# A change to a kernel

A Trainium2 kernel in Tile. Each change is traced through the code before it is run; then its result is given, and at the end why.

## The inputs

From the reference program:

~~~python
D_MODEL = 1024
BATCH = 1
SEQ = 2048
DEPTH = 1
D_INNER = D_MODEL
HEAD_DIM = 64
N_HEADS = D_INNER // HEAD_DIM
N_MIXERS = 2
GRID_W = 64
NA_ROWS = 8
NA_COLS = 16
NA_QBLOCK = 16
NA_KBLOCK = NA_QBLOCK + NA_COLS
DIL_PAIRS = ((128, 1), (512, 4), (2048, 16))
N_DIL_GROUPS = len(DIL_PAIRS)
RMS_EPS = 1e-6
NEG_INF = -1e30
kernel_name = "hybrid_natten_dilated_encoder"
_drawn_inputs = setup_inputs
def setup_inputs(seed: int = 0) -> dict:
    key = jax.random.key(seed)
    ks = jax.random.split(key, 10)
    f32 = jnp.float32
    n_in_a = 4 * D_INNER
    n_in_b = (3 * N_DIL_GROUPS + 1) * D_INNER
    return {
        "x": jax.random.normal(ks[0], (BATCH, SEQ, D_MODEL), f32),
        "norm_0": 1.0 + 0.02 * jax.random.normal(ks[1], (D_MODEL,), f32),
        "w_in_0": jax.random.normal(ks[2], (D_MODEL, n_in_a), f32) * D_MODEL ** -0.5,
        "rpb_0": 0.02 * jax.random.normal(ks[3], (N_HEADS, 2 * NA_ROWS - 1, 2 * NA_COLS - 1), f32),
        "w_out_0": jax.random.normal(ks[4], (D_INNER, D_MODEL), f32) * D_INNER ** -0.5,
        "norm_1": 1.0 + 0.02 * jax.random.normal(ks[5], (D_MODEL,), f32),
        "w_in_1": jax.random.normal(ks[6], (D_MODEL, n_in_b), f32) * D_MODEL ** -0.5,
        "w_out_1": jax.random.normal(ks[7], (D_INNER, D_MODEL), f32) * D_INNER ** -0.5,
        "norm_f": 1.0 + 0.02 * jax.random.normal(ks[8], (D_MODEL,), f32),
    }
def setup_inputs(seed=0):
    import zlib
    import numpy as np
    out = dict(_drawn_inputs(seed))
    spreads = {}
    factors = {'norm_0': 8.0, 'rpb_0': 24.106, 'norm_f': 8.985}
    for name, (base, spread) in spreads.items():
        noise = np.random.default_rng([zlib.crc32(name.encode()), seed]).standard_normal(out[name].shape)
        drawn = base * np.exp(spread * noise) if base else spread * noise
        out[name] = __import__('jax').numpy.asarray(drawn.astype(out[name].dtype))
    for name, factor in factors.items():
        out[name] = (out[name] * factor).astype(out[name].dtype)
    return out
~~~

## The kernel

This version passes the check below. Parts that the changes do not touch are left out, as marked.

~~~python
from contextlib import ExitStack
import numpy as np
import concourse.bass as bass
import concourse.tile as tile
from concourse import mybir
from concourse._compat import with_exitstack
from concourse.masks import make_identity
F32 = mybir.dt.float32
F32R = mybir.dt.float32r
BF16 = mybir.dt.bfloat16
I32 = mybir.dt.int32
AF = mybir.ActivationFunctionType
OP = mybir.AluOpType
PSUM = bass.MemoryType.PSUM
DRAM = bass.MemoryType.DRAM
S, D, H, HD = 2048, 1024, 16, 64
ROWS, GW, KH, KW = 32, 64, 8, 16
NK = D // 128
NU = 4 * D // 256
NP = H // 2
RPB_ROWS, RPB_W = 26, 32
EPS = 1e-6
ROOT = (0.703952253, 2.38924456)
ROOT_K = 2 * (2 * ROOT[0]) ** 2
NF_SCALE = -2 * ROOT[0] * 0.375 * ROOT_K ** 2
NEG = -1e30
RES_BUFS, RES_EARLY = 3, 1
KEY_ROWS = [(0, 11), (4, 19), (12, 27), (20, 32)]
KEY_COLS = [(0, 24), (8, 40), (24, 56), (40, 64)]
ROW_TYPE = [0, 1, 1, 2]
COL_TYPE = [0, 1, 1, 2]
TYPE_ROWS = [(0, 11), (-4, 11), (-4, 8)]
TYPE_COLS = [(0, 24), (-8, 24), (-8, 16)]
MASK_N = [[(u1 - u0) * (v1 - v0) for v0, v1 in TYPE_COLS] for u0, u1 in TYPE_ROWS]
MASK_ALL = sum(sum(n) for n in MASK_N[:2])
LAST_ALL = sum(MASK_N[2])
KINDS = {"q": 0, "k": 4, "v": 8, "g": 12}
def mask_table():
    out = []
    for t, (u0, u1) in enumerate(TYPE_ROWS):
        T = (0, 1, 3)[t]
        for c, (v0, v1) in enumerate(TYPE_COLS):
            C = (0, 1, 3)[c]
# ... lines 44 to 51 left out
def strips(C):
    out = []
    for s in range(KEY_COLS[C][0] // 8, KEY_COLS[C][1] // 8):
        halves = [h for h in range(2) if abs(2 * C + h - s) <= 1]
        out.append((s, s - KEY_COLS[C][0] // 8, halves[0] * 64, len(halves) * 64))
    return out
@with_exitstack
def build(ctx, tc, x, xr, xt, wg, rpb, last, w_out, n0, nf, masks, out):
    nc = tc.nc
    ctx.enter_context(tc.manual_schedule())
    dram = ctx.enter_context(tc.tile_pool(name="dram", bufs=1, space=DRAM))
    qd = [dram.tile([128, S], F32, name=f"qd{p}") for p in range(NP)]
    kd = [dram.tile([128, S], F32, name=f"kd{p}") for p in range(NP)]
    sgd = [dram.tile([128, S], F32, name=f"sgd{p}") for p in range(NP)]
    vd = [dram.tile([4, S, 128], F32, name=f"vd{u}") for u in range(2)]
    ogd = [dram.tile([128, 4, NP, 128], F32, name=f"ogd{T}") for T in range(4)]
    def pool(name, bufs):
        p = ctx.enter_context(tc.tile_pool(name=name, bufs=bufs))
        return lambda shape, dt, nm: p.tile(shape, dt, name=nm, tag=name)
    one = ctx.enter_context(tc.tile_pool(name="one", bufs=1))
# ... lines 72 to 78 left out
    def vh(shape, dt, nm):
        if not vhalf:
            t = vp([128, 1024], dt, nm)
            vhalf.extend((t[:, :512], t[:, 512:]))
        return vhalf.pop(0)
# ... lines 84 to 89 left out
    def sixths():
        t = pt([128, 3072], F32R, "sixths")
        return [t[:, i * 512:i * 512 + 512] for i in range(6)]
# ... lines 93 to 95 left out
    tiny = ctx.enter_context(tc.tile_pool(name="tiny", bufs=6))
    banks = ctx.enter_context(tc.tile_pool(name="banks", bufs=8, space=PSUM))
    def bank(n, name):
        return banks.tile([128, n], F32, name=name, tag="bank")
# ... lines 100 to 104 left out
    ident = one.tile([128, 128], F32, name="ident")
    make_identity(nc, ident)
    ones = one.tile([128, 128], F32, name="ones")
    nc.vector.memset(ones, 1.0)
    onesr = one.tile([128, 128], F32R, name="onesr")
    rt = one.tile([128, 16], F32, name="rt")
    rth = one.tile([128, 8], F32, name="rth")
    g0 = one.tile([128, NK], F32, name="g0")
    accs = [one.tile([128, 512], F32, name=f"acc{i}") for i in range(2)]
    nc.scalar.dma_start(g0, n0)
    def rsqrt(y, m, n):
        h = tiny.tile([128, 8], I32, name="h")[:, :n]
        a = tiny.tile([128, 8], F32, name="a")[:, :n]
        nc.vector.tensor_scalar(h, m.bitcast(I32), 1, None, op0=OP.arith_shift_right)
        nc.vector.tensor_scalar(y.bitcast(I32), h, -1, 0x5F3759DF, op0=OP.mult, op1=OP.add)
        for _ in range(3):
            nc.vector.tensor_tensor(a, y, y, OP.mult)
            nc.vector.scalar_tensor_tensor(a, a, -0.5, m, op0=OP.mult, op1=OP.mult)
            nc.vector.scalar_tensor_tensor(y, a, 1.5, y, op0=OP.add, op1=OP.mult)
    MK = []
    def load_masks():
        MK.append(mkp([128, MASK_ALL], BF16, "mk"))
        nc.sync.dma_start(MK[0], masks)
# ... lines 128 to 131 left out
    def load_item(it):
        kind, a, b = it
        t = raws[it] = raw([128, 512], F32, "raw")
        asked_at[it] = now()
        if kind == "x":
            nc.sync.dma_start(t, xt[a * 128:(a + 1) * 128, b * 512:(b + 1) * 512])
        elif kind == "w":
            nc.sync.dma_start(t, wg[a[0], :, 512 * b:512 * b + 512])
        else:
            nc.sync.dma_start(t, w_out[a * 128:(a + 1) * 128, b * 512:(b + 1) * 512])
# ... lines 142 to 169 left out
    def square(t, half, tile_):
        c = t // 4
        if c not in rows:
            rows[c] = tiny.tile([128, 8], F32, name="ss")
        i = 2 * (t % 4) + half
        nc.scalar.activation(tile_, tile_, AF.Square, accum_out=rows[c][:, i:i + 1])
    def stats(c):
        ss = rows.pop(c)
        m = tiny.tile([128, 8], F32, name="m")[:, :4]
        nc.vector.tensor_tensor(m, ss[:, 0:8:2], ss[:, 1:8:2], OP.add)
        nc.vector.tensor_scalar(m, m, 1.0 / D, EPS, op0=OP.mult, op1=OP.add)
        rsqrt(rt[:, 4 * c:4 * c + 4], m, 4)
        if c < 2:
            nc.vector.tensor_scalar(rth[:, 4 * c:4 * c + 4], rt[:, 4 * c:4 * c + 4], 0.5, None, op0=OP.mult)
    dgs = {}
    def diagonal(c):
        dg = ev([128, 512], F32, "dg")
        for i in range(4):
            nc.vector.tensor_scalar(dg[:, i * 128:(i + 1) * 128], ident, rt[:, 4 * c + i:4 * c + i + 1], None,
                                    op0=OP.mult)
        dgs[c] = h, l = ev([128, 512], F32R, "dgh"), ev([128, 512], F32R, "dgl")
        nc.scalar.activation(h, dg, AF.Copy)
        nc.vector.tensor_tensor(l, dg, h.bitcast(F32), OP.subtract)
    def spread_rstd(c):
        p = bank(512, "prb")
        h, l = dgs.pop(c)
        nc.tensor.matmul(p, onesr, h, start=True, stop=False)
        nc.tensor.matmul(p, onesr, l, start=False, stop=True)
        rb[c] = rbp([128, 512], F32, "rb")
        if c < 2:
            nc.scalar.activation(lay("k", rb[c]), of("k", p), AF.Copy)
        else:
            nc.scalar.activation(rb[c], p, AF.Copy)
    def reorder_rstd(c):
        t = rbp([128, 512], F32, "rb")
        nc.scalar.activation(t.rearrange("p (s r c) -> p s r c", r=8, c=8),
                             rb[c].rearrange("p (r s c) -> p s r c", s=8, c=8), AF.Copy)
        rb[c] = t
    def units(k, j):
        return [KINDS[k] + j + i for i in range(2 if k == "v" else 1)]
# ... lines 210 to 213 left out
    for n, (k, j, ph, c) in enumerate(halves):
# ... lines 215 to 219 left out
    for n, (k, j, ph, c) in enumerate(halves):
# ... lines 221 to 226 left out
    AHEAD = 5
    clock = [0.0]
    runs = [0]
    def now():
        return clock[0] + 26 * runs[0]
# ... lines 232 to 237 left out
            def tiles_(a, b):
                return (a[0] // 2 * 2, a[1], b) if KINDS["v"] <= a[0] < KINDS["g"] else (*a, b)
# ... lines 240 to 246 left out
    def load_ahead():
        while state["loaded"] < min(len(items), state["used"] + AHEAD):
            load_item(items[state["loaded"]])
            state["loaded"] += 1
    quiet = [False]
    def consume(n, asked=False, turn=False):
        for _ in range(n):
            load_ahead()
            if attending[0] and not asked and not turn:
                return
            if state["used"] == len(items) or not may_use(items[state["used"]]):
                return
            if attending[0] and now() - asked_at[items[state["used"]]] < 36 and not asked:
                return
            it = items[state["used"]]
            state["used"] += 1
            use_item(it)
    def need(it):
        while it in items[state["used"]:]:
            before = state["used"]
            consume(1, True)
            assert state["used"] > before, (it, items[state["used"]])
    def of(kind, t):
        return t.rearrange("p (r c s) -> p r s c", c=8, s=8) if kind == "k" else t.rearrange("p (n s) -> p s n", s=8)
    def lay(kind, t):
        return t.rearrange("p (r s c) -> p r s c", s=8, c=8) if kind == "k" else t.rearrange("p (s n) -> p s n", s=8)
    later = []
    def store(key, lag, f):
        n = len(later)
        while n and later[n - 1][0] > clock[0] + lag:
            n -= 1
        later.insert(n, (clock[0] + lag, key, f))
    def due(n):
        clock[0] += n
        while later and later[0][0] <= clock[0]:
            later.pop(0)[2]()
    written = set()
    def must(*keys):
        assert all(k in written for k in keys), keys
        for n in range(len(later) - 1, -1, -1):
            if later[n][1] in keys:
                for _ in range(n + 1):
                    later.pop(0)[2]()
                break
    def evac(kind, hp, c, p, then):
        tmp = ev([128, 512], F32, "tmp")
        nc.vector.tensor_tensor(lay(kind, tmp), of(kind, p), lay(kind, rb[c]), OP.mult)
        then.append(lambda: give(kind, hp, c, tmp))
    def give(kind, hp, c, t, bank_=False):
        while sum(e[1][0] in "kqg" for e in later) > 1:
            later.pop(0)[2]()
        s = slice(c * 512, c * 512 + 512)
        written.add((kind, hp, c))
        to, at = (lambda o: lay(kind, o), of(kind, t)) if bank_ else (lambda o: o, t)
        if kind == "g":
            sg = ev([128, 512], F32, "sg")
            nc.scalar.activation(to(sg), at, AF.Tanh, scale=0.5)
            nc.vector.scalar_tensor_tensor(to(sg), to(sg), 1.0, at, op0=OP.add, op1=OP.mult)
            store(("g", hp, c), 12, lambda: nc.sync.dma_start(sgd[hp][:, s], sg))
            return
        if bank_:
            t = ev([128, 512], F32, kind)
            nc.scalar.activation(to(t), at, AF.Copy, scale=HD ** -0.5 if kind == "q" else 1.0)
        elif kind == "q":
            nc.scalar.activation(t, t, AF.Copy, scale=HD ** -0.5)
        store((kind, hp, c), 12, lambda: nc.sync.dma_start((qd if kind == "q" else kd)[hp][:, s], t))
    def group(w, a, c, n):
        p = bank(512, "pp")
        for k in range(NK):
            if k in (1, 4, 7):
                consume(1)
            b = 2 * a + k // 4
            cols = slice(k % 4 * 128, k % 4 * 128 + 128)
            need(("w", w, b))
            need(("x", k, c))
            nc.tensor.matmul(p, wh[w, b][:, cols], hh[k, c], start=(k == 0), stop=False)
            yield 1
            nc.tensor.matmul(p, wh[w, b][:, cols], hl[k, c], start=False, stop=False)
            yield 1
            nc.tensor.matmul(p, wl[w, b][:, cols], hh[k, c], start=False, stop=(k == NK - 1))
            if k % 4 == 3 and n == last_use["w", w]:
                freed.add((*w, b))
            yield 1
        return p
    def evac_v(u, t, p):
        v = ev([128, 512], F32, "v")
        nc.scalar.activation(v, p, AF.Copy, scale=rth[:, t:t + 1] if t < 8 else 0.5)
        dst = vd[u].rearrange("h n d -> n h d")[t * 128:t * 128 + 128]
        written.add(("v", u, t))
        store(("v", u, t), 8, lambda: nc.sync.dma_start(dst, v.rearrange("p (h d) -> p h d", h=4)))
    order7 = (1, 6, 2, 7, 5, 4, 3)
    uses = {1: ("A11", "B11"), 2: ("A12", "B21"), 3: ("S4", "B22"), 4: ("A22", "T4"),
            5: ("S1", "T1"), 6: ("S2", "T2"), 7: ("S3", "T3")}
    quarter = {"A11": 0, "A12": 1, "A21": 2, "A22": 3}
    def seven_products(us, c0, X1, also):
        seq = [(n, P) for n in range(len(us)) for P in order7]
        last = len(us) - 1
        A, F, B, U = {}, {}, {}, {}
        made = [0]
        def load_w(n, f):
            A[n, f] = raw([128, 512], F32, "raw")
            k, j = us[n]
            b = 512 * quarter[f]
            nc.sync.dma_start(A[n, f], wg[KINDS[k] + j, :, b:b + 512])
        def form(n, P):
            src = A[n, uses[P][0]]
            F[n, P] = t = wp([128, 2, 512], F32R, "f")
            nc.scalar.activation(t[:, 0], src, AF.Copy)
            nc.vector.tensor_tensor(t[:, 1], src, t[:, 0].bitcast(F32), OP.subtract)
        def sum_(n, f):
            a, b, o = {"S1": ("A21", "A22", OP.add), "S2": ("S1", "A11", OP.subtract),
                       "S3": ("A11", "A21", OP.subtract), "S4": ("A12", "S2", OP.subtract)}[f]
            A[n, f] = xp([128, 512], F32, "s") if f in ("S1", "S2") else A[n, {"S3": "A21", "S4": "A12"}[f]]
            nc.vector.tensor_tensor(A[n, f], A[n, a], A[n, b], o)
        def product(n, P):
            if P in (1, 6, 5):
                B[n, P] = bank(512, "pp")
                for Q in {1: (2,), 6: (7, 4), 5: (3,)}[P]:
                    B[n, Q] = B[n, P]
            x, t = X1[uses[P][1]], F.pop((n, P))
            for k in range(4):
                c = slice(k * 128, k * 128 + 128)
                for m in range(3):
                    nc.tensor.matmul(B[n, P], t[:, int(m == 2), c], x[k][int(m == 1)],
                                     start=P in (1, 6, 5) and k == 0 and m == 0, stop=k == 3 and m == 2,
                                     skip_group_check=True)
                    due(1)
        def keep(n):
            kind = us[n][0]
            U[n, 1] = ep([128, 512], F32, "p1")
            nc.scalar.activation(lay(kind, U[n, 1]), of(kind, B[n, 1]), AF.Copy)
        def add(n, i, P):
            kind = us[n][0]
            U[n, i] = xp([128, 512], F32, "u")
            nc.vector.tensor_tensor(lay(kind, U[n, i]), of(kind, B[n, P]), lay(kind, U[n, 1]), OP.add)
        def out_(n, a, c, P, u, then):
            kind, j = us[n]
            tmp = ev([128, 512], F32, "tmp")
            nc.vector.tensor_tensor(lay(kind, tmp), of(kind, B[n, P]), lay(kind, u), OP.add)
            if c0 == 0:
                nc.gpsimd.tensor_tensor(tmp, tmp, rb[c], OP.mult)
            then.append(lambda: give(kind, 2 * j + a, c, tmp))
        def ahead(i, lead=6):
            n, j = divmod(i, 7)
            if j == 5 and n + 2 <= last:
                for f in ("A21", "A22", "A11"):
                    load_w(n + 2, f)
            if j == 0 and n + 1 <= last:
                load_w(n + 1, "A12")
            while made[0] < len(seq) and made[0] <= i + lead:
                form(*seq[made[0]])
                made[0] += 1
            f = {0: "S1", 1: "S2", 2: "S3", 4: "S4"}.get(j)
            if f and n + 1 <= last:
                sum_(n + 1, f)
        def run():
            then = []
            for i, (n, P) in enumerate(seq):
                product(n, P)
                kind, j = us[n]
                now, then = then, []
                if P == 1:
                    keep(n)
                elif P == 6:
                    add(n, "2", 6)
                elif P == 2:
                    if c0 == 0:
                        evac(kind, 2 * j, c0, B[n, 2], then)
                    else:
                        then.append(lambda kind=kind, j=j, p=B[n, 2]: give(kind, 2 * j, c0, p, True))
                elif P == 7:
                    add(n, "3", 7)
                elif P == 5:
                    out_(n, 1, c0 + 1, 5, U[n, "3"], then)
                elif P == 4:
                    out_(n, 1, c0, 4, U[n, 1], then)
                elif P == 3:
                    out_(n, 0, c0 + 1, 3, U[n, "2"], then)
                for f in now:
                    f()
                ahead(i)
                also(n - last, i - 7 * n)
            for f in then:
                f()
        return ahead, run
    def gain(f, k):
        r = 4 * (int(f[1]) - 1) + k
        return g0[:, r:r + 1]
    def load_x(c0, f, k, to, cols=slice(0, 512)):
        r, c = int(f[1]) - 1, int(f[2]) - 1 + c0
        nc.sync.dma_start(to[:, cols], xt[(4 * r + k) * 128:(4 * r + k + 1) * 128, c * 512 + cols.start:c * 512 + cols.stop])
    def normed(f, c, k, t):
        nc.vector.scalar_tensor_tensor(t, t, gain(f, k), rb[c], op0=OP.mult, op1=OP.mult)
    def split_to(h, l, t, scale):
        if scale is None:
            nc.scalar.activation(h, t, AF.Copy)
            nc.vector.tensor_tensor(l, t, h.bitcast(F32), OP.subtract)
        else:
            nc.scalar.activation(h, t, AF.Copy, scale=scale)
            nc.vector.scalar_tensor_tensor(l, t, scale, h.bitcast(F32), op0=OP.mult, op1=OP.subtract)
    VR, W = {}, {}
    def load_v0(u, a, b, t=None, cols=slice(0, 512), by=nc.sync):
        key = u, a, b
        if key not in VR:
            VR[key] = t or raw([128, 512], F32, "raw")
        o = 512 * b
        by.dma_start(VR[key][:, cols], wg[KINDS["v"] + 2 * u + a, :, o + cols.start:o + cols.stop])
    def split_v(u, a, b, ks=(0, 1), by=None, fresh=True):
        t = VR[u, a, b].rearrange("p (k c) -> p k c", c=256)
        if ks[0] == 0 and (a == 0 if by is None else a == 1) and fresh:
            W[u, b] = wp([128, 2, 512], F32R, "wh"), wp([128, 2, 512], F32R, "wl")
        s, k = slice(a * 256, a * 256 + 256), slice(ks[0], ks[-1] + 1)
        h, l = W[u, b][0][:, k, s], W[u, b][1][:, k, s]
        if by is None:
            nc.scalar.activation(h, t[:, k], AF.Copy)
        else:
            by.tensor_copy(h, t[:, k])
        nc.vector.tensor_tensor(l, t[:, k], h.bitcast(F32), OP.subtract)
        if (a, ks[-1]) == (1, 1):
            for a in range(2):
                del VR[u, a, b]
    ps = {}
    def values_of(X1, u, ts, ks):
        for t in ts:
            if ks[0] == 0:
                ps[t] = bank(512, "pv")
        for k in ks:
            x = X1["B%d%d" % (k // 4 + 1, ts[0] // 4 % 2 + 1)][k % 4]
            h, l = W[u, k // 2][0][:, k % 2], W[u, k // 2][1][:, k % 2]
            for m, (a, b) in enumerate(((x[0], h), (x[0], l), (x[1], h))):
                for t in ts:
                    o = slice(t % 4 * 128, t % 4 * 128 + 128)
                    nc.tensor.matmul(ps[t], a[:, o], b, start=k == 0 and m == 0, stop=k == NK - 1 and m == 2)
                    due(1)
    def place_of(slot_):
        return slot_[0]([128, slot_[1]], F32R, "t")[:, :512] if isinstance(slot_, tuple) else slot_
    X2 = {}
    L2 = {}
    more_rows = {}
    def stage_one():
        us = [("k", j) for j in range(4)] + [(k, j) for j in range(4) for k in "qg"]
        X1 = {f: [(xs([128, 512], F32R, "h"), xs([128, 512], F32R, "l")) for _ in range(4)]
              for f in ("B12", "B11", "B21", "B22")}
        spot = mkp([128, 3, 512], F32, "spot")
        land = {f: [p([128, n], F32, "land")[:, :512] for _ in range(4)]
                for f, p, n in (("x22", xp, 512), ("x11", vh, 512))}
        land["x12"] = [kp([128, 960], F32, "land")[:, :512] for _ in range(2)] + [xp([128, 512], F32, "land") for _ in range(2)]
        sixth = sixths()
        land["x21"] = [spot[:, k] for k in range(3)] + [lp([128, 512], F32, "land")]
        slots = [(mp, 512)] * 8 + [(sp, 512)] * 2 + sixth[:2] + [(vh, 512)] * 4
        slots += sixth[2:] + [(mp, 512)] * 2 + [(qp, 512)] * 2
        def load(f, k):
            load_x(0, f, k, land[f][k])
        def split(f, t, k, scale=None):
            if f == "T1":
                X1.setdefault(f, []).append((xs([128, 512], F32R, "h"), xs([128, 512], F32R, "l")))
            elif f[0] == "T":
                X1.setdefault(f, []).append((place_of(slots.pop(0)), place_of(slots.pop(0))))
            split_to(*X1[f][k], t, scale and gain(scale, k))
        rows_in = {}
        def load_rows(*hs):
            for t, j in hs:
                rows_in[t, j] = mp([128, 512], F32, "row")
                nc.sync.dma_start(rows_in[t, j], xr[t * 128:t * 128 + 128, 512 * j:512 * j + 512])
        def square_rows(*hs):
            for t, j in hs:
                square(t, j, rows_in.pop((t, j)))
        def also(n, i):
            m = n + len(us) - 1
            if (m, i) == (4, 0):
                reorder_rstd(0)
# ... lines 518 to 545 left out
            if n == 0:
# ... lines 547 to 569 left out
                elif i in (4, 5):
                    for k in (0, 1) if i == 4 else (2, 3):
                        split_to(*X2["B21"][k], L2["x21"][k], None)
                    if i == 5:
                        split_v(0, 0, 2)
                        split_v(0, 1, 2)
        norms = {(-2, 3): ("x11", 0), (-2, 5): ("x11", 1), (-1, 0): ("x11", 2), (-1, 1): ("x11", 3),
                 (-1, 3): ("x21", 0), (-1, 4): ("x21", 1), (-1, 5): ("x21", 2), (-1, 6): ("x21", 3)}
        ahead, run = seven_products(us, 0, X1, also)
        parts_ = slice(0, 256), slice(256, 512)
        load_v0(0, 0, 0, cols=parts_[0], by=nc.scalar)
        load_x(0, "x11", 0, land["x11"][0], parts_[0])
        nc.scalar.activation(onesr, ones, AF.Copy)
        load_v0(0, 1, 0, cols=parts_[0])
        load_x(0, "x11", 0, land["x11"][0], parts_[1])
        load_v0(0, 0, 0, cols=parts_[1])
        load_v0(0, 1, 0, cols=parts_[1])
        load("x11", 1)
        for b in (1, 2, 3):
            for j in range(2):
# ... lines 590 to 597 left out
        halves_of = lambda c: [(4 * c + t, j) for t in range(4) for j in range(2)]
        load_rows(*halves_of(0)[:6])
        for k in range(4):
            load("x22", k)
        for k in range(NK):
            if k == 0:
                for h in range(2):
                    if h == 0:
                        split_v(0, 1, 0, (0,), nc.vector)
                    split_to(*(t[:, parts_[h]] for t in X1["B11"][0]), land["x11"][0][:, parts_[h]], gain("x11", 0))
                    if h == 0:
                        split_v(0, 0, 0, (0,), fresh=False)
                    values_of(X1, 0, (2 * h, 2 * h + 1), (0,))
                continue
            elif k == 1:
                split_v(0, 0, 0, (1,))
                split_v(0, 1, 0, (1,))
            elif k in (2, 3):
                split_v(0, 0, 1, (k - 2,))
                split_v(0, 1, 1, (k - 2,))
            elif k % 2 == 0:
                split_v(0, 0, k // 2)
                split_v(0, 1, k // 2)
            f = "x%d1" % (k // 4 + 1)
            split("B" + f[1:], land[f][k % 4], k % 4, f)
            values_of(X1, 0, (0, 1, 2, 3), (k,))
        for k in range(4):
            split("B12", land["x12"][k], k, "x12")
        square_rows(*halves_of(0)[:6])
        load_rows(*halves_of(0)[6:])
        for a, b in ((0, 0), (1, 0), (0, 1), (1, 1)):
            load_v0(1, a, b)
        values_of(X1, 0, (4, 5), range(4))
        for k in range(4):
            split("B22", land["x22"][k], k, "x22")
        square_rows(*halves_of(0)[6:])
        load_rows(*halves_of(1)[:4])
        values_of(X1, 0, (4, 5), range(4, 8))
        stats(0)
        for t in range(4):
            evac_v(0, t, ps[t])
        square_rows(*halves_of(1)[:4])
        load_rows(*halves_of(1)[4:])
        for a, b in ((0, 2), (1, 2), (0, 3), (1, 3)):
            load_v0(1, a, b, ev([128, 512], F32, "raw") if b == 3 else None)
        for b in range(4):
            values_of(X1, 0, (6, 7), (2 * b, 2 * b + 1))
            if b == 0:
                split_v(1, 0, 0)
# ... lines 647 to 649 left out
                for t in (4, 5):
                    evac_v(0, t, ps[t])
            else:
                split_v(1, 0, b)
                split_v(1, 1, b)
        for k in range(4):
            y = ev([128, 512], F32, "y")
            a, b, c = land["x11"][k], land["x12"][k], land["x22"][k]
            nc.scalar.activation(y, b, AF.Copy, scale=gain("x12", k))
            nc.vector.tensor_tensor(b, b, a, OP.subtract)
            nc.vector.scalar_tensor_tensor(c, c, gain("x22", k), y, op0=OP.mult, op1=OP.subtract)
            nc.vector.scalar_tensor_tensor(a, a, gain("x11", k), c, op0=OP.mult, op1=OP.add)
        for t in (6, 7):
            evac_v(0, t, ps[t])
        def tile_v(t, *do):
            values_of(X1, 1, (t,), range(NK))
            for f in do:
                f()
        def t4():
            for k in range(4):
                d = land["x21"][k]
                nc.vector.scalar_tensor_tensor(d, d, gain("x21", k), land["x11"][k], op0=OP.mult, op1=OP.subtract)
        def some(f, x, *ks):
            return lambda: [split(f, land[x][k], k) for k in ks]
        def slot(*is_):
            return lambda: [ahead(i, -1) for i in is_]
        def t1(*ks):
            return lambda: [split("T1", land["x12"][k], k, "x11") for k in ks]
        v = lambda t: lambda: evac_v(1, t, ps[t])
        tile_v(4, some("T2", "x11", 0, 1, 2, 3))
        tile_v(5, v(4), t4, slot(-9), some("T3", "x22", 0, 1))
        tile_v(6, v(5), some("T3", "x22", 2, 3), slot(-8, -7))
        tile_v(7, v(6), lambda: diagonal(0), some("T4", "x21", 0), slot(-6))
        tile_v(0, v(7), lambda: spread_rstd(0), some("T4", "x21", 1), lambda: diagonal(1))
        tile_v(1, v(0), lambda: spread_rstd(1), t1(0, 1, 2))
        tile_v(2, v(1), t1(3), some("T4", "x21", 2, 3))
        values_of(X1, 1, (3,), (0, 1))
        v(2)()
        ahead(-5)
        values_of(X1, 1, (3,), (2, 3))
        ahead(-4)
        ahead(-3)
        values_of(X1, 1, (3,), (4, 5))
        ahead(-2)
        values_of(X1, 1, (3,), (6, 7))
        ahead(-1)
        v(3)()
        run()
    def stage_two():
        x12, x11, x21 = L2["x12"], L2["x11"], L2["x21"]
        x22 = [xp([128, 512], F32, "land") for _ in range(4)]
        sixth = sixths()
        for k in range(4):
            load_x(2, "x22", k, x22[k])
        slots = {"T2": [(mp, 512)] * 8,
                 "T3": [(sp, 512)] * 2 + sixth[:5] + [(lp, 512)],
                 "T4": [(vh, 512)] * 4 + [(mp, 512)] * 2 + [sixth[5], (qp, 512)]}
        def also(n, i):
            if n == 0:
# ... lines 709 to 716 left out
                        f()
                if i in (1, 2, 3, 4):
                    consume(1)
                if i == 5:
                    consume(2)
                if i in (4, 5):
                    bias(0, 0, i - 4)
                if i == 3:
                    load_k(0, 0)()
                    load_q(0, 0)()
        ahead, run = seven_products(units_two, 2, X2, also)
        def pair(u, ts, *do):
            for b in range(4):
                values_of(X2, u, ts, (2 * b, 2 * b + 1))
                if b < len(do):
                    do[b]()
        def both(*fs):
            return lambda: [f() for f in fs]
        def block(f, x, *ks):
            def g():
                if f not in X2:
                    X2[f] = [(xs([128, 512], F32R, "h"), xs([128, 512], F32R, "l")) for _ in range(4)]
                for k in ks:
                    normed(f, 3, k, x[k])
                    split_to(*X2[f][k], x[k], None)
            return g
        def w(u, b):
            return lambda: [split_v(u, a, b) for a in range(2)]
        def lw(u, *bs):
            return lambda: [load_v0(u, a, b) for b in bs for a in range(2)]
        def v(u, *ts):
            return lambda: [evac_v(u, t, ps[t]) for t in ts]
        def t123(*ks):
            def g():
                for k in ks:
                    a, b, c = x11[k], x12[k], x22[k]
                    nc.vector.tensor_tensor(c, c, b, OP.subtract)
                    nc.vector.tensor_tensor(b, b, a, OP.subtract)
                    nc.vector.tensor_tensor(a, a, c, OP.add)
            return g
        def t4(*ks):
            def g():
                for k in ks:
                    nc.vector.tensor_tensor(x21[k], x21[k], x11[k], OP.subtract)
            return g
        def form(f, x, *ks):
            def g():
                for k in ks:
                    h, l = (place_of(a) for a in slots[f][2 * k:2 * k + 2])
                    X2.setdefault(f, []).append((h, l))
                    split_to(h, l, x[k], None)
            return g
        def t1(*ks):
            def g():
                for k in ks:
                    split_to(*X2["B12"][k], x12[k], None)
                X2["T1"] = X2["B12"]
            return g
        pair(0, (8, 9), both(w(0, 3), lambda: spread_rstd(3)), both(lw(1, 0), block("B12", x12, 0, 1)), block("B12", x12, 2, 3),
             block("B22", x22, 0, 1))
        pair(0, (10, 11), both(v(0, 8, 9), block("B22", x22, 2, 3)), t123(0), t123(1), lw(1, 1))
        pair(0, (12, 13), v(0, 10, 11), t123(2), t123(3), both(t4(0, 1, 2, 3), lw(1, 2)))
        pair(0, (14, 15), both(v(0, 12, 13), w(1, 0)), both(w(1, 1), lw(1, 3)), w(1, 2), w(1, 3))
        pair(1, (12,), v(0, 14, 15), form("T2", x11, 0), form("T2", x11, 1))
        pair(1, (13,), both(v(1, 12), form("T2", x11, 2)), form("T2", x11, 3))
        pair(1, (14,), both(v(1, 13), form("T3", x22, 0)), form("T3", x22, 1))
        pair(1, (15,), both(v(1, 14), lambda: ahead(-9, -1)), form("T3", x22, 2), form("T3", x22, 3))
        pair(1, (8,), both(v(1, 15), lambda: ahead(-8, -1)), t1(0), t1(1), lambda: ahead(-7, -1))
        pair(1, (9,), both(v(1, 8), t1(2)), t1(3), lambda: ahead(-6, -1), form("T4", x21, 0))
        pair(1, (10,), both(v(1, 9), form("T4", x21, 1)), form("T4", x21, 2), form("T4", x21, 3))
        pair(1, (11,), both(v(1, 10), lambda: ahead(-5)), lambda: ahead(-4), both(lambda: ahead(-3), lambda: ahead(-2)),
             both(lambda: ahead(-1), v(1, 11)))
        for k in range(4):
            hh[k, 2], hl[k, 2] = X2["B11"][k]
            hh[k, 3], hl[k, 3] = X2["B12"][k]
            hh[4 + k, 2], hl[4 + k, 2] = X2["B21"][k]
            hh[4 + k, 3], hl[4 + k, 3] = X2["B22"][k]
        run()
    def projections():
        for n, (kind, j, ph, c) in enumerate(halves):
            state["half"] = n
            w = (KINDS[kind] + j, ph)
            for a in range(2):
                if n == len(halves) - 5 and a == 0:
                    for k in range(RES_EARLY):
                        load_res(*turns_[k])
                if n == len(halves) - 1:
                    if a == 0:
                        load_og(0)
# ... lines 806 to 810 left out
                state["event"] = clock[0]
                give(kind, 2 * j + a, c, p, True)
            state["done_halves"] = n + 1
    KT, VT, QT, EM, SG, E = {}, {}, {}, {}, {}, {}
# ... lines 815 to 817 left out
    N = len(pairs)
    lastp = {T: p for p, T in order}
    def slot(T, p):
        return 7 if p == lastp[T] else p - (p > lastp[T])
    def width(C):
        return KEY_COLS[C][1] - KEY_COLS[C][0]
    def load_k(p, T):
        r0, r1 = KEY_ROWS[T]
        n = (r1 - r0) * GW
        must(*[("k", p, c) for c in range(r0 // 8, (r1 + 7) // 8)])
        def keys():
            t = kp([128, 960], F32, "kt")
            KT[p, T] = t.rearrange("p (r c) -> p r c", c=GW)
            nc.sync.dma_start(t[:, :n], kd[p][:, r0 * GW:r1 * GW])
        return keys
    def load_q(p, T):
        must(("q", p, T))
        def queries():
            QT[p, T] = qp([128, 512], F32, "q")
            nc.sync.dma_start(QT[p, T], qd[p][:, T * 512:T * 512 + 512])
        return queries
    def load_v(p, T):
        r0, r1 = KEY_ROWS[T]
        must(*[("v", p // 4, t) for t in range(r0 // 2, (r1 + 1) // 2)])
        rows = vd[p // 4][p % 4].rearrange("(k s) d -> k s d", s=8)[8 * r0:8 * r1]
        VT[p, T] = t = vp([128, 1024], F32, "vt").rearrange("p (s d) -> p s d", s=8)
        nc.sync.dma_start(t[:8 * (r1 - r0)], rows)
    def load_sg(p, T):
        must(("g", p, T))
        SG[p, T] = sp([128, 512], F32, "sgt")
        nc.sync.dma_start(SG[p, T], sgd[p][:, T * 512:T * 512 + 512])
    def load_e(p, ty, pool_=None, homes=None):
        r0, r1 = (4, 15) if ty == 0 else (0, 15)
        def rows(s):
            t = (homes[s] if homes else (pool_ or ep)([128, 512], F32, "e"))[:, :480]
            E[p, s] = t.rearrange("p (u v) -> p u v", v=32)
            nc.sync.dma_start(t[:, r0 * 32:r1 * 32], rpb[2 * p + s][:, r0 * 32:r1 * 32])
        return [lambda: rows(0), lambda: rows(1)]
    def bias(p, ty, cty):
        m0 = sum(sum(n) for n in MASK_N[:ty]) + sum(MASK_N[ty][:cty])
        (u0, u1), (v0, v1) = TYPE_ROWS[ty], TYPE_COLS[cty]
        n = MASK_N[ty][cty]
        sh = lambda a: a.rearrange("p (s u v) -> p s u v", u=u1 - u0, v=8)
        for s in range(2):
            t = mp([128, 512], F32, "em")[:, :n]
            EM[p, ty, cty, s] = t
            (nc.gpsimd if attending[0] or not s else nc.vector).tensor_tensor(
                sh(t), E[p, s][:, u0 + 4:u1 + 4, v0 + 8:v1 + 8].rearrange("p u (s v) -> p s u v", v=8), sh(MK[0][:, m0:m0 + n]), OP.add)
# ... lines 866 to 872 left out
        fs = []
        at = 0
# ... lines 875 to 880 left out
    X, PT, O, ST = {}, {}, {}, {}
    def scores(i, between=None):
# ... lines 883 to 894 left out
        ST[i] = st = tiny.tile([128, 12], F32, name="st")
        for j, (C, pst) in enumerate(got):
# ... lines 897 to 904 left out
            for s in range(2):
                o = 2 * j + s
                nc.scalar.activation(X[i, C][s], X[i, C][s], AF.Exp, bias=st[:, o:o + 1], scale=-1.0,
                                     accum_out=st[:, 4 + o:5 + o])
    def normalise(i, both=False, between=None):
        st = ST.pop(i)
        nc.vector.reciprocal(st[:, 8:12], st[:, 4:8])
        for j, C in enumerate(pairs[i][2]):
            if j and between:
                between()
            for s in range(2):
                o = 8 + 2 * j + s
                if both and j:
                    nc.scalar.activation(X[i, C][s], X[i, C][s], AF.Copy, scale=st[:, o:o + 1])
                else:
                    nc.gpsimd.tensor_scalar(X[i, C][s], X[i, C][s], st[:, o:o + 1], 1.0, op0=OP.mult, op1=OP.mult)
    def split(C):
        return [b for b in strips(C) if b[3] == 128], [b for b in strips(C) if b[3] == 64]
    def places(m):
        p, T = order[m]
        put, at = {}, [1024, 1024]
# ... lines 926 to 943 left out
        def copy(b):
            w = (512, 512, 384)[b]
            for h in range(2):
                (nc.vector.tensor_copy if h else lambda o, i_: nc.scalar.activation(o, i_, AF.Copy))(
                    t[:k, h, b * 512:b * 512 + w], banks_[b, h][:k, :w])
# ... lines 949 to 997 left out
            def keep():
                nc.sync.dma_start(ogd[T][:, :, slot(T, p)], og.rearrange("p (i q) -> p i q", i=4))
                written.add(("og", p, T))
                stored_at[p, T] = clock[0]
            def direct():
                t = lp([128, 512], F32R, "last")
                LAST[T] = h, l = t[:, :256], t[:, 256:]
                nc.scalar.activation(h, og[:, :256], AF.Copy)
                nc.vector.tensor_tensor(l, og[:, :256], h.bitcast(F32), OP.subtract)
# ... lines 1007 to 1010 left out
    def late_loads():
        for j in range(2):
            nc.sync.dma_start(accs[j], bass.AP(tensor=nf.tensor, offset=nf.offset + 512 * j,
                                               ap=[[0, 128], [1, 512]]))
            store(("nf", j), 36, lambda j=j: nc.scalar.activation(accs[j], accs[j], AF.Copy, scale=float(D) ** 0.5 * NF_SCALE))
        late["nf"] = accs
    RES, G, Y = {}, {}, {}
    tiles = S // 128
    def parts(n):
        T, i = divmod(n, 4)
        return NK - 1 if T == 3 and i < 2 else NK
    def og_ready(n):
        T = n // 4
        return all(("og", p, T) in written and clock[0] - stored_at[p, T] >= 12 for p in range(NP)
                   if slot(T, p) < parts(n))
    def whole(n):
        return parts(n) == NK or n // 4 in LAST
    def load_og(n):
        T, i = divmod(n, 4)
        must(*[("og", p, T) for p in range(NP) if slot(T, p) < parts(n)])
        G[n] = t = wp([128, NK, 128], F32, "ograw")
        nc.sync.dma_start(t[:, :parts(n)], ogd[T][:, i, :parts(n)])
    def load_res(n, j):
        RES[n, j] = rbp([128, 512], F32, "xr")
        nc.sync.dma_start(RES[n, j], x[n * 128:n * 128 + 128, 512 * j:512 * j + 512])
    def split_og(n):
        t = G[n]
        state["event"] = clock[0]
        h, l = wp([128, NK, 128], F32R, "gh"), wp([128, NK, 128], F32R, "gl")
        for j in range(2):
            s = slice(4 * j, min(4 * j + 4, parts(n)))
            nc.scalar.activation(h[:, s], t[:, s], AF.Copy)
            nc.vector.tensor_tensor(l[:, s], t[:, s], h[:, s].bitcast(F32), OP.subtract)
        G[n] = [(h[:, i], l[:, i]) for i in range(parts(n))]
        if parts(n) < NK:
            q = slice(n % 4 * 128, n % 4 * 128 + 128)
            G[n].append((LAST[n // 4][0][:, q], LAST[n // 4][1][:, q]))
    squared = [0]
    def add_rows(n, j, ps):
        xr = RES.pop((n, j))
        state["event"] = clock[0]
        if j == 0:
            Y[n] = [], tiny.tile([128, 8], F32, name="st3")
# ... lines 1054 to 1073 left out
        def square():
            nc.scalar.activation(xr, y, AF.Square, scale=0.5 ** 0.5, accum_out=st[:, j:j + 1])
            squared[0] += 1
        store(("y", n, j), 5, square)
    def finish(n):
        y, st = Y[n]
        h, r, a = st[:, 2:3], st[:, 3:4], st[:, 4:5]
        def root():
# ... lines 1082 to 1092 left out
            nc.vector.scalar_tensor_tensor(r, a, 5 / ROOT_K ** 2, r, op0=OP.add, op1=OP.mult)
        def scale():
            if n == tiles - 1:
                nc.scalar.activation(y[0], y[0], AF.Copy, scale=r)
                nc.vector.tensor_scalar(y[1], y[1], r, None, op0=OP.mult)
            else:
                for j in range(2):
                    nc.vector.scalar_tensor_tensor(y[j], y[j], r, late["nf"][j], op0=OP.mult, op1=OP.mult)
        def send():
            for j in range(2):
                (nc.scalar if n == tiles - 1 and j == 0 else nc.sync).dma_start(
                    out[n * 128:n * 128 + 128, 512 * j:512 * j + 512], y[j])
# ... lines 1105 to 1112 left out
    def run_roots(most=99):
        while roots and most and (roots[0][0] <= clock[0] or ended[0]):
            most -= 1
            _, n, root, scale, send = roots.pop(0)
            root()
            store(("y", n), 18, scale)
            store(("y", n), 36, send)
# ... lines 1120 to 1124 left out
    def rows_due():
        n = ready["split"]
        return (n < ready["loaded"] and "turn" in ready and place[n] <= ready["turn"] + 3 and now() - late["loaded_at"][n] >= 40 and whole(n) \
                and sum(1 if hasattr(g, "rearrange") else 2 for g in G.values()) <= 6)
    def split_rows():
        n = ready["split"]
        if rows_due():
            split_og(n)
            ready["split"] += 1
            return True
    def outputs():
        loaded_at = late["loaded_at"] = {0: -1e9, 1: -1e9}
        def more_rows():
            load_res(*turns_[ready["res"]])
            ready["res"] += 1
        def ahead(k, i=0):
            n = ready["loaded"]
            if n < tiles and place[n] <= k + 4 and og_ready(n):
                load_og(n)
                loaded_at[n] = now()
                ready["loaded"] += 1
            if ready["res"] < min(squared[0] + RES_BUFS, k + 3, len(turns_)):
                more_rows()
            n = ready["split"]
            ready["turn"] = k
            if ended[0] and n < ready["loaded"] and place[n] <= k + 2 and now() - loaded_at[n] >= 28 and whole(n):
                split_og(n)
                ready["split"] += 1
# ... lines 1153 to 1187 left out
    first = 16
# ... lines 1189 to 1198 left out
    def feed(n, calm=0):
        credit[0] += n
        while credit[0] > 0 or credit[0] > -calm_debt and clock[0] - state["event"] < calm:
# ... lines 1202 to 1213 left out
            due(got)
    def later_loads(fs, lag, step):
        for k, f in enumerate(fs):
            store(("load",), lag + k * step, f)
    def all_loads():
        while any(e[1][0] == "load" for e in later):
            later.pop(0)[2]()
    def next_sums(m):
        return next((n for n in range(m + 1, cycles) if order[n][1] < 2), None)
# ... lines 1223 to 1237 left out
    def tables(m, *ctys):
        p, T = order[m]
        for cty in ctys:
            bias(p, ROW_TYPE[T], cty)
# ... lines 1242 to 1245 left out
    for m in range(cycles + 1):
# ... lines 1247 to 1276 left out
        sums = next_sums(m) == m + 1
        if m:
            turns(m - 1)
            first_sums = m + 2 if m + 2 in pair_steps else m + 1 if sums and m + 1 not in pair_steps else None
            if first_sums:
                after = tiny.tile([128, 12], F32, name="st")
# ... lines 1283 to 1311 left out
def kernel(**inputs):
# ... lines 1313 to 1325 left out
    last, at = [], MASK_ALL
# ... lines 1327 to 1347 left out
    args = [nc.dram_tensor(f"in_{n}_dram", a.shape, mybir.dt.from_np(a.dtype), kind="ExternalInput").ap()
            for n, a in arrays.items()]
    args.append(nc.dram_tensor("out_0_dram", (S, D), F32, kind="ExternalOutput").ap())
# ... lines 1351 to 1356 left out
~~~

## The check

Each version is built for the chip and then run in the instruction-level simulator with its race detector on. The run must end, and the outputs must be finite and agree with the reference within bounds. A version can fail by a data race, a semaphore race, a deadlock, NaN or inf, wrong values, a read of memory that it has not written, or a refusal by the build. The simulator fills memory that was never written with NaN and refuses most reads of bytes that still belong to an earlier tile. Tile gives a tile its slot at its first write; tiles of one tag take their slots in the order in which the code first writes them, while other ready work may be reordered; a deadlock over slots is found when the kernel is built.

## Change 1, to the kernel above

~~~diff
--- before.py
+++ after.py
@@ -466,18 +466,27 @@
             for a in range(2):
                 del VR[u, a, b]
     ps = {}
-    def values_of(X1, u, ts, ks):
-        for t in ts:
-            if ks[0] == 0:
+    def two_halves(pa, pb, As, Bs, first, last):
+        for ph in range(2):
+            for i, ((a, am), (b, bm)) in enumerate(zip(As, Bs)):
+                for p, w, m, r in ((pa, a, am, 64 * ph), (pb, b, bm, 64 - 64 * ph)):
+                    nc.tensor.matmul(p, w[r:r + 64], m[r:r + 64], start=first and ph == 0 and i == 0,
+                                     stop=last and ph == 1 and i == len(As) - 1, skip_group_check=True)
+                    due(0.5)
+    def values_of(X1, u, ts, ks, grain=24):
+        if ks[0] == 0:
+            for t in ts:
                 ps[t] = bank(512, "pv")
+        todo = []
         for k in ks:
             x = X1["B%d%d" % (k // 4 + 1, ts[0] // 4 % 2 + 1)][k % 4]
             h, l = W[u, k // 2][0][:, k % 2], W[u, k // 2][1][:, k % 2]
-            for m, (a, b) in enumerate(((x[0], h), (x[0], l), (x[1], h))):
-                for t in ts:
-                    o = slice(t % 4 * 128, t % 4 * 128 + 128)
-                    nc.tensor.matmul(ps[t], a[:, o], b, start=k == 0 and m == 0, stop=k == NK - 1 and m == 2)
-                    due(1)
+            todo += [(x[0], h), (x[0], l), (x[1], h)]
+        for g in range(0, len(todo), grain):
+            for t in ts[::2]:
+                o = [slice(i % 4 * 128, i % 4 * 128 + 128) for i in (t, t + 1)]
+                two_halves(ps[t], ps[t + 1], *([(a[:, c], b) for a, b in todo[g:g + grain]] for c in o),
+                           first=ks[0] == 0 and g == 0, last=ks[-1] == NK - 1 and g + grain >= len(todo))
     def place_of(slot_):
         return slot_[0]([128, slot_[1]], F32R, "t")[:, :512] if isinstance(slot_, tuple) else slot_
     X2 = {}
@@ -607,7 +616,7 @@
                     split_to(*(t[:, parts_[h]] for t in X1["B11"][0]), land["x11"][0][:, parts_[h]], gain("x11", 0))
                     if h == 0:
                         split_v(0, 0, 0, (0,), fresh=False)
-                    values_of(X1, 0, (2 * h, 2 * h + 1), (0,))
+                    values_of(X1, 0, (2 * h, 2 * h + 1), (0,), 1)
                 continue
             elif k == 1:
                 split_v(0, 0, 0, (1,))
@@ -620,7 +629,7 @@
                 split_v(0, 1, k // 2)
             f = "x%d1" % (k // 4 + 1)
             split("B" + f[1:], land[f][k % 4], k % 4, f)
-            values_of(X1, 0, (0, 1, 2, 3), (k,))
+            values_of(X1, 0, (0, 1, 2, 3), (k,), 1 if k < 4 else 3)
         for k in range(4):
             split("B12", land["x12"][k], k, "x12")
         square_rows(*halves_of(0)[:6])
@@ -661,10 +670,12 @@
             nc.vector.scalar_tensor_tensor(a, a, gain("x11", k), c, op0=OP.mult, op1=OP.add)
         for t in (6, 7):
             evac_v(0, t, ps[t])
-        def tile_v(t, *do):
-            values_of(X1, 1, (t,), range(NK))
-            for f in do:
-                f()
+        def pair_v(t, *do):
+            n = NK // len(do)
+            for b, fs in enumerate(do):
+                values_of(X1, 1, (t, t + 1), range(n * b, n * b + n))
+                for f in fs:
+                    f()
         def t4():
             for k in range(4):
                 d = land["x21"][k]
@@ -676,24 +687,12 @@
         def t1(*ks):
             return lambda: [split("T1", land["x12"][k], k, "x11") for k in ks]
         v = lambda t: lambda: evac_v(1, t, ps[t])
-        tile_v(4, some("T2", "x11", 0, 1, 2, 3))
-        tile_v(5, v(4), t4, slot(-9), some("T3", "x22", 0, 1))
-        tile_v(6, v(5), some("T3", "x22", 2, 3), slot(-8, -7))
-        tile_v(7, v(6), lambda: diagonal(0), some("T4", "x21", 0), slot(-6))
-        tile_v(0, v(7), lambda: spread_rstd(0), some("T4", "x21", 1), lambda: diagonal(1))
-        tile_v(1, v(0), lambda: spread_rstd(1), t1(0, 1, 2))
-        tile_v(2, v(1), t1(3), some("T4", "x21", 2, 3))
-        values_of(X1, 1, (3,), (0, 1))
-        v(2)()
-        ahead(-5)
-        values_of(X1, 1, (3,), (2, 3))
-        ahead(-4)
-        ahead(-3)
-        values_of(X1, 1, (3,), (4, 5))
-        ahead(-2)
-        values_of(X1, 1, (3,), (6, 7))
-        ahead(-1)
-        v(3)()
+        pair_v(4, (some("T2", "x11", 0, 1, 2, 3),), (v(4), v(5), t4, slot(-9), some("T3", "x22", 0, 1)))
+        pair_v(6, (some("T3", "x22", 2, 3), slot(-8, -7)), (v(6), lambda: diagonal(0), some("T4", "x21", 0), slot(-6)))
+        pair_v(0, (v(7), lambda: spread_rstd(0), some("T4", "x21", 1), lambda: diagonal(1)),
+               (v(0), lambda: spread_rstd(1), t1(0, 1, 2)))
+        pair_v(2, (v(1), t1(3)), (some("T4", "x21", 2, 3), lambda: ahead(-5)), (lambda: ahead(-4), lambda: ahead(-3)),
+               (lambda: ahead(-2), lambda: ahead(-1), v(2), v(3)))
         run()
     def stage_two():
         x12, x11, x21 = L2["x12"], L2["x11"], L2["x21"]
@@ -777,15 +776,13 @@
         pair(0, (10, 11), both(v(0, 8, 9), block("B22", x22, 2, 3)), t123(0), t123(1), lw(1, 1))
         pair(0, (12, 13), v(0, 10, 11), t123(2), t123(3), both(t4(0, 1, 2, 3), lw(1, 2)))
         pair(0, (14, 15), both(v(0, 12, 13), w(1, 0)), both(w(1, 1), lw(1, 3)), w(1, 2), w(1, 3))
-        pair(1, (12,), v(0, 14, 15), form("T2", x11, 0), form("T2", x11, 1))
-        pair(1, (13,), both(v(1, 12), form("T2", x11, 2)), form("T2", x11, 3))
-        pair(1, (14,), both(v(1, 13), form("T3", x22, 0)), form("T3", x22, 1))
-        pair(1, (15,), both(v(1, 14), lambda: ahead(-9, -1)), form("T3", x22, 2), form("T3", x22, 3))
-        pair(1, (8,), both(v(1, 15), lambda: ahead(-8, -1)), t1(0), t1(1), lambda: ahead(-7, -1))
-        pair(1, (9,), both(v(1, 8), t1(2)), t1(3), lambda: ahead(-6, -1), form("T4", x21, 0))
-        pair(1, (10,), both(v(1, 9), form("T4", x21, 1)), form("T4", x21, 2), form("T4", x21, 3))
-        pair(1, (11,), both(v(1, 10), lambda: ahead(-5)), lambda: ahead(-4), both(lambda: ahead(-3), lambda: ahead(-2)),
-             both(lambda: ahead(-1), v(1, 11)))
+        pair(1, (12, 13), both(v(0, 14, 15), form("T2", x11, 0)), form("T2", x11, 1), form("T2", x11, 2), form("T2", x11, 3))
+        pair(1, (14, 15), both(v(1, 12, 13), form("T3", x22, 0)), both(form("T3", x22, 1), lambda: ahead(-9, -1)),
+             form("T3", x22, 2), form("T3", x22, 3))
+        pair(1, (8, 9), both(v(1, 14, 15), lambda: ahead(-8, -1)), t1(0, 1), both(lambda: ahead(-7, -1), t1(2)),
+             both(t1(3), lambda: ahead(-6, -1), form("T4", x21, 0)))
+        pair(1, (10, 11), both(v(1, 8, 9), form("T4", x21, 1)), both(form("T4", x21, 2), lambda: ahead(-5)),
+             both(form("T4", x21, 3), lambda: ahead(-4), lambda: ahead(-3)), both(lambda: ahead(-2), lambda: ahead(-1), v(1, 10, 11)))
         for k in range(4):
             hh[k, 2], hl[k, 2] = X2["B11"][k]
             hh[k, 3], hl[k, 3] = X2["B12"][k]
~~~

### Trace

1. The diff, hunk by hunk.
- Hunk 1: adds `two_halves`, which issues each product as two 64-partition matmuls (`w[r:r + 64]`, `m[r:r + 64]`) into banks `pa`, `pb` with `skip_group_check=True`. `values_of` gathers `todo`, cuts it by `grain`, and walks `ts[::2]` with `ps[t]`, `ps[t + 1]` (tag "bank", 8 slots, `[128, 512]` F32).
- Hunk 2: `grain=1` for k = 0, tiles (0,1) and (2,3).
- Hunk 3: tiles (0,1,2,3), `grain` 1 for k < 4, else 3.
- Hunk 4: `tile_v` becomes `pair_v`, with `n = NK // len(do)` k-values per part.
- Hunk 5: four `pair_v` calls for u = 1 in `stage_one`, moving the `v`, `split`, `ahead` and `diagonal` callbacks.
- Hunk 6: `stage_two` u = 1 goes from eight single tiles to four pairs.

2. Are the new operands legal? `a` is `x[0][:, c]`, an F32R `[128,128]` slice, cut to `[64,128]` at partition 0 or 64. `b` is `W[..][:, k % 2]`, `[128,512]`, cut to `[64,512]` with the same `r`. The output is all 128 partitions by 512 fp32, one bank. The Trainium skill, "TensorE: Matmul & The Clock Gate", takes the row tile position from where both operands start in SBUF, among 0/32/64/96, and the column position from the output's start. Here that gives (0,0) or (64,0), both allowed.

3. Is the sum complete? Per bank, `ph` = 0 and 1 cover rows 0:64 and 64:128 of every pair in the chunk. `pa` takes 0 then 64, `pb` takes 64 then 0. `o` gives columns `t % 4 * 128` and `(t+1) % 4 * 128`. Every `ts` starts on an even tile, so both tiles share the block `ts[0] // 4 % 2 + 1`: (4,5) and (6,7) give 2, (8,9) gives 1, (12,13) gives 2. The contraction is whole.

4. Are `start` and `stop` placed once per bank? `start=first and ph == 0 and i == 0` holds for the first `pa` matmul and the first `pb` matmul when `ks[0] == 0 and g == 0`. With ts = (0,1), ks = (0,), grain 1, g runs 0,1,2 and only g = 0 starts. With ks = (7,), grain 3, g = 0 gives `0 + 3 >= 3`, so the stop falls on ph 1, i = 2. In `pair_v(2, ...)` n = 2 and ks runs (0,1) to (6,7), 6 entries each, under grain 24. Each start clears only its own bank, so the flags are right.

5. Which writes follow each other on TensorE? Take ts = (0,1), ks = (0,), grain 1, g = 0, where `len(As)` = 1:
- M1: `ps[0]`, rows 0:64, start
- M2: `ps[1]`, rows 64:128, start
- M3: `ps[0]`, rows 64:128
- M4: `ps[1]`, rows 0:64
Then g = 1 begins with M5: `ps[0]`, rows 0:64. M1 and M2 are different row tiles in different banks, which is the intended overlap. M1 and M3 are different row tiles writing the same bank on all four quadrants, and so are M2 and M4, and M3 and M5.

6. Does anything keep M3 off `ps[0]` until M1 has finished? The printed lines between them are M2 and `due(0.5)`. `due` only advances the Python `clock` and runs deferred `later` entries, none of which is a TensorE wait on M1. Tile gives two TensorE instructions on one bank queue order only, which does not suffice across row tiles. Its guard against this is a separate PSUM tile per row tile, and `ps[0]` is one tile receiving both. The Trainium skill, "PSUM — Partial Sum Buffer", states that different row tiles may not reach one bank at the same time and that software must synchronise them. It reports error 1004 for such writes at four or more fp32 columns, and these have 512.

7. Does M2 serve as the separator? TensorE matmuls start and end in program order, but matmuls of different row groups run concurrently, starting a few ns apart. M3 shares rows 64:128 with M2. If that makes M3 begin as M2 stops streaming, then M1, started just before M2, has also stopped streaming, yet its results still drain to PSUM while the next fill begins. Ordered ends give end(M1) ≤ end(M3), not end(M1) ≤ start(M3). The Trainium skill does not say that an intervening same-row matmul closes this window. No semaphore or drain is added, so the pair stays unordered as to completion.

8. Does a larger `grain` remove it? With grain 24 and ks = range(4), ph 0 issues 12 pairs, ending `pa` rows 0, `pb` rows 64. Then ph 1 opens with `pa` rows 64, two instructions after the last `pa` rows-0 write. The distance at each switch is the same as in step 5. The next call on the same banks switches back at that distance too, unless an operand wait intervenes. The pattern occurs in every call, first in the k = 0, h = 0 call of `stage_one`.

9. Are the evacuations after their stops? `pair_v(4)`: `v(4)`, `v(5)` run after ks 4..7. `pair_v(6)`: `v(6)` after the last part, `v(7)` in the first part of `pair_v(0)`. `v(0)` follows the last part of `pair_v(0)`, `v(1)` sits in `pair_v(2)`, and `v(2)`, `v(3)` come last. In `stage_two`, `v(1, 12, 13)`, `v(1, 14, 15)` and `v(1, 8, 9)` run one pair late, and `v(1, 10, 11)` after b = 3. All 16 tiles of u = 1 are read once, each after its stop.

10. Are the banks enough? During `pair_v(0)` the live tiles are `ps[7]`, `ps[0]`, `ps[1]` and one "prb": at most 4 or 5 of 8. In `stage_two` two pairs are live, 4 banks.

11. Do moved writes land before old readers? `t1` in `stage_two` overwrites `X2["B12"]`, which tiles 12 to 15 read. It first runs in `pair(1, (8, 9))`, after both those pairs are traced, and tiles 8 to 11 read B11 and B21. `t4` still follows the T2 splits of `land["x11"]`. The `slots.pop` order stays T2, T3, T4. `sum_` order S1 (-7), S2 (-6), S3 (-5), S4 (-3) is kept, after the loads at -9 and -7. The `wp` slots taken by `ahead(-5)` onward compete with `W[1, b]`. `ahead(-5)` forms two tiles after k = 2,3, when `W[1,0]` and `W[1,1]` are finished, as before. The pool sizes are left out, so no slot deadlock can be shown or excluded from the printed lines.

12. Weighing. Values, flags, bank counts and callback order close on printed lines. The open fault is in steps 5 to 8: two row tiles write one PSUM bank with only queue order and one matmul between them. It is present on every schedule and met in the first value matmuls. A slot deadlock or a build refusal of 64-row F32R operands has no printed line behind it. The doubt is whether the detector counts the intervening same-row matmul as separation, in which case the version would pass. The forecast is a PSUM bank conflict reported as a data race.

Verdict before the run: it fails with a data race (chance of passing: 36 in 100).

### Result

The version failed with a data race.

~~~text
PsumBankConflict: PSUM bank conflict (core 0): PE WRITE(pv_271) and the earlier PE WRITE(pv_271) both use PSUM bank 7, partitions 0-31, and nothing orders them: the earlier instruction is PE instruction #17 and engine PE is only synchronized with PE instructions through #0. PSUM collision: two Tensor Engine matmuls from different row tiles (stationary operands at SBUF partitions 0 and 64, tiling mode 64x128) write the same PSUM bank quadrant (partitions 0-127 and 0-127) without ordering. The PE array runs different row tiles of one tiling mode concurrently; on trn2 this is NRT error 1004 (PSUM_COLLISION) at 4 or more fp32 columns per matmul and silently wrong sums at 1-2 columns.
Prior Instruction I-273 :  PE Matmult wait:S[Activation_49]>=3 out=[dt.float32@pv_271_set:[[512, 128], [1, 512]]] in=[dt.float32r@wh_263_set:[[1024, 64], [1, 512]], dt.float32r@h_176_set:[[512, 64], [1, 128]]] start_tensor_calc=True stop_tensor_calc=False tile_size=(64, 128) tile_position=(0, 0) 
Current Instruction I-275 :  PE Matmult out=[dt.float32@pv_271_set:[[512, 128], [1, 512]]] in=[dt.float32r@wh_263_set+65536:[[1024, 64], [1, 512]], dt.float32r@h_176_set+32768:[[512, 64], [1, 128]]] start_tensor_calc=False stop_tensor_calc=False tile_size=(64, 128) tile_position=(64, 0) 
~~~

## Trying a fix

Steps 5 to 8 found this fault. The earlier matmul, I-273 (PE instruction #17), is M1, and I-275 is M3: positions (0, 0) and (64, 0) in one `pv_271`, with PE synchronized only through #0. A repair must give each row tile its own bank wherever eight banks suffice, and add the partial sums at evacuation.

~~~diff
--- before.py
+++ after.py
@@ -329,7 +329,11 @@
             yield 1
         return p
+    pv_upper = {}
     def evac_v(u, t, p):
         v = ev([128, 512], F32, "v")
-        nc.scalar.activation(v, p, AF.Copy, scale=rth[:, t:t + 1] if t < 8 else 0.5)
+        scale = rth[:, t:t + 1] if t < 8 else 0.5
+        nc.scalar.activation(v, p, AF.Copy, scale=scale)
+        if t in pv_upper:
+            nc.vector.scalar_tensor_tensor(v, pv_upper.pop(t), scale, v, op0=OP.mult, op1=OP.add)
         dst = vd[u].rearrange("h n d -> n h d")[t * 128:t * 128 + 128]
         written.add(("v", u, t))
@@ -468,14 +472,17 @@
     ps = {}
     def two_halves(pa, pb, As, Bs, first, last):
-        for ph in range(2):
-            for i, ((a, am), (b, bm)) in enumerate(zip(As, Bs)):
-                for p, w, m, r in ((pa, a, am, 64 * ph), (pb, b, bm, 64 - 64 * ph)):
-                    nc.tensor.matmul(p, w[r:r + 64], m[r:r + 64], start=first and ph == 0 and i == 0,
-                                     stop=last and ph == 1 and i == len(As) - 1, skip_group_check=True)
-                    due(0.5)
+        for i, (va, vb) in enumerate(zip(As, Bs)):
+            for into, (w, m) in ((pa, va), (pb, vb)):
+                n = 128 // len(into)
+                for h, p in enumerate(into):
+                    nc.tensor.matmul(p, w[n * h:n * h + n], m[n * h:n * h + n], start=first and i == 0,
+                                     stop=last and i == len(As) - 1)
+                    due(1 / len(into))
     def values_of(X1, u, ts, ks, grain=24):
         if ks[0] == 0:
             for t in ts:
                 ps[t] = bank(512, "pv")
+                if u or ts[0] > 3:
+                    pv_upper[t] = bank(512, "pv")
         todo = []
         for k in ks:
@@ -486,5 +493,6 @@
             for t in ts[::2]:
                 o = [slice(i % 4 * 128, i % 4 * 128 + 128) for i in (t, t + 1)]
-                two_halves(ps[t], ps[t + 1], *([(a[:, c], b) for a, b in todo[g:g + grain]] for c in o),
+                into = [[ps[i]] + ([pv_upper[i]] if i in pv_upper else []) for i in (t, t + 1)]
+                two_halves(*into, *([(a[:, c], b) for a, b in todo[g:g + grain]] for c in o),
                            first=ks[0] == 0 and g == 0, last=ks[-1] == NK - 1 and g + grain >= len(todo))
     def place_of(slot_):
~~~

No bank now receives two row tiles within one tile's life, and reuse waits for its reader. Tiles 0 to 3 of u = 0 stay full height, since they are live beside (4, 5): 4 + 4 banks. Late evacuation of a pair also peaks at 4 + 4 of 8. The risks are a left-out bank user, the added Vector read, and a slot fault in the moved callbacks; a pass is somewhat more likely than not. Chance of passing: 66 in 100.

The patched version passed the check.

The run confirms that the build and the check accept two row-tile banks per output; it was not run on a chip. The patch cures the fault. It gives up row tiles for tiles 0 to 3 of u = 0, and the `ph` order within a chunk. "A repair must give each row tile its own bank" is too strong: an explicit wait between the two writes would also order them.

## Why change 1 failed

The rule comes from the Trainium skill, "PSUM — Partial Sum Buffer": different row tiles must not write one bank at once, and software must synchronise them. Before the change, the matmuls into `ps[t]` used all 128 rows, a single row tile, so queue order sufficed. A chip is exposed too: that page reports error 1004 from 4 fp32 columns upward, and these matmuls have 512 (not run on a chip).

The trace in hindsight. The forecast was right, by the real cause. Steps 5 and 6 decided it, in the k = 0, h = 0 call named in step 8. Two side claims are false, and neither bears on the fault. Step 11 says that `ahead(-5)` runs after k = 2,3 "as before", but the earlier kernel ran it after k = 0,1, of tile 3 in `stage_one` and of tile 11 in `stage_two`, when only `W[1, 0]` was finished. Step 8 says that the next use of the same banks switches back "at that distance too", but with ts = (0,1,2,3) the matmuls of tiles 2 and 3, four at `grain` 1 and twelve at `grain` 3, also come between.

The first result settles the doubt of steps 7 and 12 for the checker: the intervening matmul M2 does not count as ordering. It also settles that the build accepts 64-row F32R operands and finds no slot deadlock. Step 11 left the `wp` slot question on left-out pool sizes and omitted the moved `ahead(-5)` in `stage_two`, which now follows k = 2,3 of the last pair instead of k = 0,1 of the last tile.

The patched version ran to the end with the column slices of step 3 and the callback order of steps 9 and 11, and its values agreed. The `start` and `stop` expressions of step 4 and the bank counts of step 10 were replaced, so no run bears them out as written. No second fault showed.

To carry over. When a change splits a 128-row contraction into 64-row matmuls, list the PSUM tile that each row position writes over the whole accumulation group. Any tile in which both positions write the same bank quadrant needs a wait or an explicit drain between the writes, or a second bank or quadrant, since alternating with another bank's matmul gives only queue order.
